# A change to a kernel

A Trainium2 kernel in raw Bass. Each change is traced through the code before it is run; then its result is given, and at the end why.

## The inputs

From the reference program:

~~~python
D_MODEL = 1024
BATCH = 1
SEQ = 512
DEPTH = 2
DEC_BATCH = 1
DEC_SEQ = 64
PAST_LEN = 256
CHUNK = 64
Q_BLOCK = 128
ROPE_THETA = 10000.0
NORM_EPS = 1e-6
NEG_INF = -1e30
A_HEADS = 8
A_D_NOPE = 64
A_D_ROPE = 32
A_D_QK = A_D_NOPE + A_D_ROPE
A_D_V = 64
A_D_CQ = 256
A_D_C = 128
A_COLS = A_D_CQ + A_D_C + A_D_ROPE
B_HEADS = 8
B_HD = 64
B_WIDTH = B_HEADS * B_HD
B_W_LORA = 64
B_A_LORA = 64
B_G_LORA = 128
B_PROJ = 3 * B_WIDTH + B_W_LORA + B_A_LORA + B_G_LORA
B_LN_EPS = 64e-5
C_HEADS = 8
C_KV_HEADS = 2
C_HD = 64
C_IDX_HEADS = 8
C_IDX_D = 64
C_TOPK = 256
C_COLS = C_HEADS * C_HD + 2 * C_KV_HEADS * C_HD + C_IDX_HEADS * C_IDX_D + C_IDX_D + C_IDX_HEADS
D_GROUPS = 4
D_WIDTH = 512
D_SPAN = 128
D_COLS = 2 * D_WIDTH
PEER_HEADS = 8
PEER_N_KEYS = 128
PEER_N_EXPERTS = PEER_N_KEYS * PEER_N_KEYS
PEER_DK = 128
PEER_TOPK = 16
PEER_BLOCK = 128
L0_IN = A_COLS + B_PROJ
L1_IN = C_COLS + D_COLS
L0_OUT_IN = A_HEADS * A_D_V + B_WIDTH
L1_OUT_IN = C_HEADS * C_HD + D_WIDTH
~~~

The reference program's inputs, by name, type and shape:

~~~text
x_prompt: float32 [1, 512, 1024]
x_sample: float32 [1, 64, 1024]
cache_a_ckv: float32 [1, 256, 128]
cache_a_krope: float32 [1, 256, 32]
state_b_wkv: float32 [1, 8, 64, 64]
state_b_shift: float32 [1, 1792]
cache_c_k: float32 [1, 256, 2, 64]
cache_c_v: float32 [1, 256, 2, 64]
cache_c_kidx: float32 [1, 256, 64]
l0_norm_mix: float32 [1024]
l0_w_in: float32 [1024, 2208]
a_q_norm: float32 [256]
a_w_uq: float32 [256, 768]
a_kv_norm: float32 [128]
a_w_ukv: float32 [128, 1024]
a_q_gain: float32 [96]
a_k_gain: float32 [96]
b_mu: float32 [1792]
b_w0: float32 [512]
b_w2: float32 [64, 512]
b_a0: float32 [512]
b_a2: float32 [64, 512]
b_g2: float32 [128, 512]
b_kk: float32 [512]
b_ka: float32 [512]
b_rk: float32 [8, 64]
b_ln_g: float32 [512]
b_ln_b: float32 [512]
l0_w_out: float32 [1024, 1024]
l0_norm_ffn: float32 [1024]
l0_peer_wq: float32 [1024, 1024]
l0_peer_keys: float32 [8, 2, 128, 64]
l0_peer_u: float32 [16384, 1024]
l0_peer_v: float32 [16384, 1024]
l1_norm_mix: float32 [1024]
l1_w_in: float32 [1024, 2376]
c_q_gain: float32 [64]
c_k_gain: float32 [64]
c_kidx_gain: float32 [64]
d_ln_g: float32 [512]
d_ln_b: float32 [512]
d_ws: float32 [4, 128, 128]
d_bs: float32 [4, 128]
l1_w_out: float32 [1024, 1024]
l1_norm_ffn: float32 [1024]
l1_peer_wq: float32 [1024, 1024]
l1_peer_keys: float32 [8, 2, 128, 64]
l1_peer_u: float32 [16384, 1024]
l1_peer_v: float32 [16384, 1024]
~~~

## The kernel

This version passes the check below. Parts that the changes do not touch are left out, as marked.

~~~python
from contextlib import ExitStack
import numpy as np
import concourse.bass as bass
from concourse import mybir
P = 128
F32 = mybir.dt.float32
U32 = mybir.dt.uint32
ALU = mybir.AluOpType
ACT = mybir.ActivationFunctionType
AX = mybir.AxisListType
D = 1024
KD = D // P
SEQ, DEC, PAST = 512, 64, 256
NT = 5
TOK = SEQ + DEC
# ... lines 16 to 19 left out
AH, ANOPE, AROPE, AQK, AV = 8, 64, 32, 96, 64
ACQ, AC = 256, 128
ACOLS = ACQ + AC + AROPE
BH, BHD, BW = 8, 64, 512
BT = 14
BPROJ = BT * P
BLN_EPS = 64e-5
DECAY = float(np.exp(-0.5))
CHK = 64
NCH = TOK // CHK
CH_, CKV, CHD = 8, 2, 64
CCOLS = 1352
DW = 512
NK = 128
PH, PK = 8, 16
# ... lines 35 to 39 left out
class Signal:
    def __init__(self, handle):
        self.h, self.base = handle, 0
    def at(self, n):
        return self.base + n
    def end(self, n):
        self.base += n
# ... lines 47 to 49 left out
    def add(self, ins):
        ins.then_inc(self.s.h, 1)
        self.n += 1
# ... lines 53 to 56 left out
class Roots:
# ... lines 58 to 74 left out
    def end(self):
        self.asked.end(self.n), self.done.end(self.n)
class Room:
    def __init__(self, flat):
        self.flat, self.at = flat, 0
    def take(self, *shape):
        n = int(np.prod(shape))
        v = self.flat[:, self.at:self.at + n]
        self.at += n
        assert self.at <= self.flat.shape[1]
        if len(shape) == 1:
            return v
        names = "abcd"[:len(shape)]
        return v.rearrange(f"p ({' '.join(names)}) -> p {' '.join(names)}", **dict(zip(names[1:], shape[1:])))
OWN = 3 * (CCOLS + 2 * DW) + 4096 + D + 83
SIDE = OWN - 2 * NT * 512
def encoder(nc, io):
    ctx = ExitStack()
    with ctx:
        def sb(stack, name, shape, dt=F32):
            return stack.enter_context(nc.sbuf_tensor(name, shape, dt))
        names = {}
        def sig(name):
            if name not in names:
                names[name] = Signal(ctx.enter_context(nc.semaphore(name)))
            return names[name]
        pairs = [ctx.enter_context(nc.psum_tensor(f"banks{i}", [P, 1024], F32)) for i in range(4)]
        bank = [pairs[i // 2][:, 512 * (i % 2):512 * (i % 2) + 512] for i in range(8)]
        X = sb(ctx, "X", [P, NT, D])
        IDN = sb(ctx, "IDN", [P, 130])
        ident = IDN[:, 0:128]
        Roots.half = IDN[:, 128:129]
        own = sb(ctx, "own", [P, OWN])
        ring = sb(ctx, "ring", [P, RING, 2 * D])
        wide = ring[:, :, :].rearrange("p r n -> p (r n)")
        side = own[:, 0:SIDE]
        done = Room(own[:, SIDE:])
# ... lines 112 to 117 stand in the diff
        def load_x(eng):
            for t in range(4):
                eng.dma_start(X[:, t, :], io["x_prompt"][0, t * P:(t + 1) * P, :]).then_inc(loaded.h, 16)
            eng.dma_start(X[0:DEC, 4, :], io["x_sample"][0]).then_inc(loaded.h, 16)
        def norm(stack, tag, gain, src_load, XN, XT, more_loads=None, place=None):
            with ExitStack() as st:
# ... lines 124 to 126 left out
                xz, sq, xn, tr, ev = (sig(n) for n in ("x_zeroed", "squares", "normed", "transposed", "evacuated"))
                nload = [0]
                roots = Roots(sig)
                with nc.Block() as block:
                    @block.sync
                    def _(sp):
                        sp.dma_start(gB[:, 0:D], gain.partition_broadcast(P)).then_inc(loaded.h, 16)
                        nload[0] += 1
                        if src_load:
                            load_x(sp)
                            nload[0] += 5
                            sp.dma_start(CST[:, :], io["cst"]).then_inc(loaded.h, 16)
                            sp.dma_start(IDN[:, :], io["idn"]).then_inc(loaded.h, 16)
# ... lines 140 to 143 left out
                    def _(act):
                        act.wait_ge(loaded.h, loaded.at(16 * nload[0]))
                        if src_load:
                            act.wait_ge(xz.h, xz.at(1))
                        for t in range(NT):
                            act.activation(junk[:, :], X[:, t, :], ACT.Square,
                                           accum_out=ss[:, t:t + 1]).then_inc(sq.h, 1)
                            act.wait_ge(sq.h, sq.base + t + 1)
                        for t in range(NT):
                            for b in range(2):
                                act.wait_ge(tr.h, tr.at(2 * t + b + 1))
                                act.activation(XT[:, 4 * b:4 * b + 4, t * P:(t + 1) * P],
                                               bank[(2 * t + b) % 4][:, :].rearrange("p (k n) -> p k n", k=4),
                                               ACT.Copy).then_inc(ev.h, 1)
                    @block.vector
                    def _(dve):
                        if src_load:
                            dve.memset(X[DEC:P, 4, :], 0.0).then_inc(xz.h, 1)
                        dve.wait_ge(loaded.h, loaded.at(16 * nload[0]))
                        asked = []
                        def mean(t):
                            dve.wait_ge(sq.h, sq.at(t + 1))
# ... lines 166 to 194 left out
        def attention(tag, rows, QT, key_of, V_of, SEL, scale, OUT, prefetch=None):
            with ExitStack() as st:
# ... lines 197 to 208 left out
                with nc.Block() as block:
# ... lines 210 to 251 left out
                    def _(dve):
# ... lines 253 to 262 left out
                        def finish(u):
                            h, j = units[u]
                            dve.wait_ge(ex.h, ex.at(u + 1))
                            dve.reciprocal(rden[:, u % 2, :], den[:, u % 3, :]).then_inc(rd.h, 1)
# ... lines 267 to 279 left out
                    def _(act):
# ... lines 281 to 289 left out
                        def copy(u):
# ... lines 291 to 295 left out
                            act.activation(ET[:, u % 2, 0:n], bank[3 + u % 2][:, 0:n], ACT.Copy).then_inc(pt.h, 1)
# ... lines 297 to 301 left out
                for s in every:
                    s.end(N)
        SH = sb(lo, "SH", [P, 3, BT])
        l0 = ExitStack()
        PA = sb(l0, "PA", [P, NT, ACOLS])
        PB = sb(l0, "PB", [P, BT, 2 + TOK])
        w_loaded = [sig(f"weights_loaded{i}") for i in range(4)]
        with ExitStack() as st:
            XT = sb(st, "XT", [P, KD, PADT])
            by, big = Room(side), Room(wide)
            W = [(by if i == 3 else big).take(KD, n) for i, n in enumerate((ACOLS, 640, 640, BPROJ - 1280))]
# ... lines 313 to 318 stand in the diff
            mm_, ev = sig("products"), sig("evacuated")
            border = sig("borders")
            with nc.Block() as block:
                @block.sync
                def _(sp):
                    sp.dma_start(SH[:, 0, :], io["shift_t"]).then_inc(border.h, 16)
                    sp.wait_ge(border.h, border.at(48))
                    sp.dma_start(io["out_b_shift_p"], SH[:, 1, :]).then_inc(stored.h, 16)
                    sp.dma_start(io["out_b_shift_s"], SH[:, 2, :]).then_inc(stored.h, 16)
                    sp.wait_ge(stored.h, stored.at(32))
# ... lines 329 to 353 left out
                def _(act):
                    n = 0
                    for t in range(NT):
                        act.wait_ge(mm_.h, mm_.at(n + 1))
                        act.activation(PA[:, t, :], bank[n % 4][:, 0:ACOLS], ACT.Copy).then_inc(ev.h, 1)
                        n += 1
                    for f in range(BT):
                        for a, b, o in ((0, SEQ, 1), (SEQ, TOK, 2)):
                            act.wait_ge(mm_.h, mm_.at(n + 1))
                            act.activation(PB[:, f, a + o:b + o], bank[n % 4][:, 0:b - a], ACT.Copy).then_inc(ev.h, 1)
                            n += 1
                @block.vector
                def _(dve):
                    dve.memset(PB[:, :, 0:1], 0.0)
                    dve.wait_ge(border.h, border.at(16))
                    dve.tensor_copy(PB[:, :, 1 + SEQ], SH[:, 0, :])
                    dve.wait_ge(ev.h, ev.at(NT + 2 * BT))
                    dve.tensor_copy(SH[:, 1, :], PB[:, :, SEQ]).then_inc(border.h, 16)
                    dve.tensor_copy(SH[:, 2, :], PB[:, :, TOK + 1]).then_inc(border.h, 16)
            for s in w_loaded:
# ... lines 374 to 380 stand in the diff
def mla(nc, io, sb, sig, bank, ident, wide, side, PA, OC, attention):
    st = ExitStack()
    big, by = Room(wide), Room(side)
    QT, KT = big.take(AH, PADT), big.take(AH, KT7 * P)
    V, MSK = by.take(KT7, AH, AV), by.take(NT, 512)
    loaded, stored, dve_chain = sig("loaded"), sig("stored"), sig("dve_chain")
    with ExitStack() as s2:
        gq, gc, gains = by.take(ACQ), by.take(AC), by.take(2, AQK)
        wuq, wukv, CQT = big.take(2, AH * AQK), big.take(AH * (ANOPE + AV)), big.take(2, PADT)
        LT = sb(s2, "LT", [P, KT7 * P])
        KRC = sb(s2, "KRC", [P, 2, AROPE])
        RT = sb(s2, "RT", [P, KT7, 32])
        CN = sb(s2, "CN", [P, NT, ACQ + AC])
        ss = sb(s2, "ssA", [P, 2, NT])
        junk = sb(s2, "junkA", [P, ACQ])
# ... lines 396 to 400 left out
        sq, cn, tr, ev = sig("squares"), sig("normed"), sig("transposed"), sig("evacuated")
# ... lines 402 to 408 left out
        with nc.Block() as block:
            @block.sync
            def _(sp):
# ... lines 412 to 416 left out
                ):
                    sp.dma_start(dst, src).then_inc(gl.h, 16)
# ... lines 419 to 424 left out
                ):
                    sp.dma_start(dst, src).then_inc(loaded.h, 16)
                sp.dma_start(MSK[:, :, :], io["mask"]).then_inc(ml.h, 16)
                sp.wait_ge(cn.h, cn.at(2 * NT))
                for t in range(4):
                    sp.dma_start(io["out_a_ckv_p"][0, t * P:(t + 1) * P, :], CN[:, t, ACQ:]).then_inc(stored.h, 16)
                    sp.dma_start(io["out_a_krope_p"][0, t * P:(t + 1) * P, :], PA[:, t, ACQ + AC:]).then_inc(stored.h, 16)
                sp.dma_start(io["out_a_ckv_s"][0], CN[0:DEC, 4, ACQ:]).then_inc(stored.h, 16)
                sp.dma_start(io["out_a_krope_s"][0], PA[0:DEC, 4, ACQ + AC:]).then_inc(stored.h, 16)
                sp.wait_ge(ml.h, ml.at(16))
                sp.wait_ge(stored.h, stored.at(160))
            @block.scalar
            def _(act):
                for t in range(NT):
                    act.activation(junk[:, :], PA[:, t, 0:ACQ], ACT.Square, accum_out=ss[:, 0, t:t + 1]).then_inc(sq.h, 1)
                    act.wait_ge(sq.h, sq.base + 2 * t + 1)
                    act.activation(junk[:, 0:AC], PA[:, t, ACQ:ACQ + AC], ACT.Square,
                                   accum_out=ss[:, 1, t:t + 1]).then_inc(sq.h, 1)
                    act.wait_ge(sq.h, sq.base + 2 * t + 2)
                for t in range(NT):
                    act.wait_ge(tr.h, tr.at(t + 1))
                    b = bank[t % 2]
                    act.activation(CQT[:, :, t * P:(t + 1) * P], b[:, 0:256].rearrange("p (k n) -> p k n", k=2),
                                   ACT.Copy).then_inc(ev.h, 1)
                    kt = t if t < 4 else 6
                    act.activation(LT[:, kt * P:(kt + 1) * P], b[:, 256:384], ACT.Copy).then_inc(ev.h, 1)
                def take(u):
                    kind, t, kt = units[u]
                    act.wait_ge(up.h, up.at(u + 1))
                    if u >= 3:
                        act.wait_ge(t2.h, t2.at(u - 2))
                    for b in range(2):
                        src = bank[2 * (u % 2) + b]
                        y = Y[:, u % 3, 4 * b:4 * b + 4, :]
                        if kind == "q":
                            ins = act.activation(y, src[:, 0:384].rearrange("p (h n) -> p h n", h=4), ACT.Copy)
                        else:
                            s4 = src[:, :].rearrange("p (h n) -> p h n", h=4)
                            act.activation(y[:, :, 0:ANOPE], s4[:, :, 0:ANOPE], ACT.Copy)
                            ins = act.activation(V[:, t, 4 * b:4 * b + 4, :], s4[:, :, ANOPE:], ACT.Copy)
                    ins.then_inc(cp.h, 1)
                def give(u):
                    kind, t, kt = units[u]
                    act.wait_ge(t2.h, t2.at(u + 1))
                    dst = QT if kind == "q" else KT
                    for b in range(2):
                        act.activation(dst[0:AQK, 4 * b:4 * b + 4, t * P:(t + 1) * P],
                                       bank[4 + 2 * (u % 2) + b][0:AQK, :].rearrange("p (h n) -> p h n", h=4),
                                       ACT.Copy).then_inc(e2.h, 1)
                act.wait_ge(loaded.h, loaded.at(16 * NL))
# ... lines 475 to 481 left out
            def _(dve):
                ch = Chain(dve, dve_chain)
                dve.wait_ge(gl.h, gl.at(64))
                dve.wait_ge(sq.h, sq.at(2 * NT))
# ... lines 486 to 492 left out
                def squares(u):
                    kind, t, kt = units[u]
# ... lines 495 to 504 left out
                dve.wait_ge(loaded.h, loaded.at(16 * NL))
# ... lines 506 to 522 left out
            def _(pe):
# ... lines 524 to 530 left out
                def lift(u):
                    kind, t, kt = units[u]
                    if u >= 2:
                        pe.wait_ge(cp.h, cp.at(u - 1))
                    for b in range(2):
                        dst = bank[2 * (u % 2) + b]
# ... lines 537 to 545 left out
                pe.wait_ge(loaded.h, loaded.at(16 * NL))
# ... lines 547 to 564 left out
def square_heads(dve, ch, y, sq, hs):
    ch(dve.tensor_tensor(sq, y, y, ALU.mult))
    ch(dve.tensor_reduce(hs, sq, AX.X, ALU.add))
def mean_heads(dve, hs, width):
    return dve.tensor_scalar(hs, hs, 1.0 / width, EPS, ALU.mult, ALU.add)
def rotate(dve, ch, y, cs, rc, rs, heads, half, done):
# ... lines 571 to 573 left out
    for a in range(2):
        ch.add(dve.tensor_tensor(rc[:, :, a, :], y4[:, :, a, :], cos.broadcast_to([P, heads, half]), ALU.mult))
        (ch if a else ch.add)(dve.tensor_tensor(rs[:, :, a, :], y4[:, :, 1 - a, :],
                                                sin.broadcast_to([P, heads, half]), ALU.mult))
    ch.add(dve.tensor_tensor(y4[:, :, 0, :], rc[:, :, 0, :], rs[:, :, 0, :], ALU.subtract))
    ins = dve.tensor_tensor(y4[:, :, 1, :], rc[:, :, 1, :], rs[:, :, 1, :], ALU.add)
    if done is None:
        ch(ins)
# ... lines 582 to 588 stand in the diff
    stackI = CST[:, 768:832]
    scanm = CST[:, 832:1408]
    loaded, stored, dve_chain = sig("loaded"), sig("stored"), sig("dve_chain")
    st = ExitStack()
    big, by = Room(wide), Room(side)
    AR, KB, VC = big.take(NCH, 4, 2, P), big.take(NCH, 4, P), big.take(NCH, 4, 64)
    BB = by.take(NCH, 4, P)
    AF = PA[:, :, :].rearrange("p t n -> p (t n)")
# ... lines 597 to 625 stand in the diff
                pool.memset(AR[:, :, :, :, :], 0.0).then_inc(zc.h, 1)
                pool.memset(BB[:, :, :, :], 0.0).then_inc(zc.h, 1)
                pool.memset(KB[:, :, :, :], 0.0).then_inc(zc.h, 1)
                pool.memset(VB[:, :, :], 0.0).then_inc(zc.h, 1)
# ... lines 630 to 706 stand in the diff
                    if p >= 2:
                        act.wait_ge(d5.h, d5.at(2 * (p - 1)))
                    for i, (dst, col) in enumerate(((T0, V_W0), (T3, V_A0))):
                        act.activation(dst[:, 0:512], bank[2 * i][:, :], ACT.Sigmoid, bias=BV[:, col + p:col + p + 1])
                        act.activation(dst[:, 512:], bank[2 * i + 1][:, 0:64], ACT.Sigmoid,
# ... lines 712 to 727 stand in the diff
                    act.activation(VC[:, 8, p, :], bank[7][:, 0:64], ACT.Copy).then_inc(vcp.h, 1)
            @block.tensor
            def _(pe):
                def lora(p):
                    w = slice(p * P, (p + 1) * P)
                    if p >= 1:
                        pe.wait_ge(zg.h, zg.at(3 * p))
                    for i, (lhs, rhs) in enumerate(((W2A[:, 0, w], LW), (W2A[:, 1, w], LW), (G2[:, w], LG))):
# ... lines 736 to 751 stand in the diff
                    pe.wait_ge(vb.h, vb.at(2 * p + 2))
                    pe.wait_ge(d5.h, d5.at(2 * p + 2))
                    for c in range(NCH):
# ... lines 755 to 765 stand in the diff
        cut = lambda buf, n, first=0: [buf[:, first + 512 * i:first + 512 * i + 512] for i in range(n)]
        doubles = lambda buf, first: buf[:, first:first + 1024].rearrange("p (q a n) -> p q a n", q=4, a=2)
        more = cut(MORE, 13) + cut(side, 5, by.at) + cut(CST, 1, 832)
        lanes = [(XF, 2560, cut(XF, 1, 4608) + more[0:9]),
                 (PF, 0, cut(PF, 10, 2048)),
                 (AF, 0, more[9:])]
        class Work:
            def __init__(self, lane):
                buf, first, slabs = lanes[lane]
                self.M1 = doubles(buf, first)
                self.M2 = doubles(buf, first + 1024)
# ... lines 777 to 792 left out
        st_sig, y_sig = sig("state_stored"), sig("y_blocks")
# ... lines 794 to 807 left out
        def pe_stage(pe, c, k):
# ... lines 809 to 831 left out
            elif k == 6:
                four(pe, b[0], w.D4, w.D4T)
                for p in range(4):
                    m = pe.transpose(b[1][:, p * P:(p + 1) * P], KB[:, c, p, :], ident)
            elif k == 7:
                m = four(pe, b[0], w.D8T, w.W2)
            elif k == 8:
                for p in range(4):
                    m = pe.transpose(b[1][:, p * P:(p + 1) * P], w.W1[:, p, :], ident)
            elif k == 9:
                m = four(pe, b[0], w.O, w.WT)
            elif k == 10:
                m = four(pe, b[1], w.NT, w.W1)
            elif k in (11, 12):
                m = four(pe, b[(k + 1) % 2], w.NT, w.W2)
            elif k == 13:
# ... lines 848 to 854 stand in the diff
                    m = pe.matmul(o, w.M2[:, p, 0, :], VC[:, c, p, :], start=False, stop=True)
            elif k == 14:
                m = four(pe, b[1], w.W2, TMP, 64)
            elif k == 15:
                for p in range(4):
                    o = b[1][:, p * 64:(p + 1) * 64]
# ... lines 861 to 863 left out
                    pe.matmul(o, AR[:, c, p, 1, :], ST[:, p, :], start=True, stop=False)
# ... lines 865 to 883 left out
        def dve_stage(dve, ch, c, k):
# ... lines 885 to 923 left out
            elif k == 15:
                ch(tt(ST[:, :, :], v64(b[1]), ST[:, :, :], ALU.add))
                tt(ST[:, :, :], ST[:, :, :], PC[:, c, :].unsqueeze(2).broadcast_to([P, 4, 64]),
                   ALU.mult).then_inc(st_sig.h, 1)
                ch(dve.tensor_reduce(ys[:, 0, :], v64(b[0]), AX.X, ALU.add))
                ch(dve.tensor_scalar(ys[:, 0, :], ys[:, 0, :], 1.0 / BHD, None, ALU.mult))
                tt(w.YC, v64(b[0]), ys[:, 0, :].unsqueeze(2).broadcast_to([P, 4, 64]),
                   ALU.subtract).then_inc(taken[lane].h, 2)
# ... lines 932 to 936 left out
            else:
                for p in range(4):
                    ins = dve.tensor_scalar(w.YQ[:, p, :], b[1][:, p * 64:(p + 1) * 64], BV[:, V_LG + p:V_LG + p + 1],
                                            BV[:, V_LB + p:V_LB + p + 1], ALU.mult, ALU.add)
# ... lines 941 to 944 left out
                o = OBT[:, :, c * 64:c * 64 + 64]
                ch(tt(o, o, w.YQ, ALU.add))
                ch(tt(o, o, G[:, :, c * 64:c * 64 + 64], ALU.mult))
                return
            ins.then_inc(taken[lane].h, parts)
        zs = sig("state_zeroed")
        wl = [sig(f"weights_loaded{i}") for i in range(2)]
        first_out = Room(wide).take(KD, D)
# ... lines 953 to 959 stand in the diff
                           made[(last - 1) % LANES].at(count(last - 1, 15) + 1))
                sp.wait_ge(stored.h, stored.at(16))
                sp.dma_start(ST[:, :, :], io["wkv_t"]).then_inc(loaded.h, 16)
                wv = io["l0_w_out"].rearrange("(k p) n -> p k n", p=P)
                for i in (1, 0):
                    k = slice(4 * i, 4 * i + 4)
                    sp.dma_start(first_out[:, k, :], wv[:, k, :]).then_inc(wl[i].h, 16)
                sp.wait_ge(st_sig.h, st_sig.at(NCH))
                sp.dma_start(io["out_b_wkv_s"], ST[:, :, :]).then_inc(stored.h, 16)
                sp.wait_ge(stored.h, stored.at(32))
            @block.tensor
            def _(pe):
                pe.wait_ge(zs.h, zs.at(2))
# ... lines 973 to 979 left out
            def _(pool):
                for c in range(NCH):
                    roots.give(pool, c, ys[:, 1, :])
            @block.vector
            def _(dve):
                ch = Chain(dve, dve_chain)
                dve.memset(ST[:, :, :], 0.0).then_inc(zs.h, 1)
# ... lines 987 to 996 stand in the diff
        for lane in range(LANES):
# ... lines 998 to 1004 stand in the diff
GROUPS = [(j, h) for j, (layer, t) in enumerate(PASSES) for h in range(4 if t == 4 else PH)]
NG = len(GROUPS)
S_ALL = NG * SLOTS
ENDS = [SLOTS * (1 + max(g for g in range(NG) if GROUPS[g][0] == j)) for j in range(len(PASSES))]
def of_slot(s):
    return PASSES[GROUPS[s // SLOTS][0]]
# ... lines 1011 to 1022 left out
class Experts:
    def __init__(self, io, sig, bank, ident, X, XN, QP, KB, ring, take):
        self.io, self.bank, self.ident = io, bank, ident
        self.X, self.XN, self.QP, self.KB, self.ring = X, XN, QP, KB, ring
# ... lines 1027 to 1031 left out
        self.OH, self.SEL, self.EF = take([2, PK, PK]), take([2, PK]), take([PK])
# ... lines 1033 to 1040 left out
        self.v_tensor, self.v_vector, self.summed = sig("v_on_tensor"), sig("v_on_vector"), sig("sums_added")
# ... lines 1042 to 1056 left out
    def act_copy(self, act, g):
# ... lines 1058 to 1060 left out
        act.activation(self.SC.rearrange("p a n -> p (a n)"), self.bank[0][:, 0:2 * NK],
                       ACT.Copy).then_inc(self.copied.h, 1)
    def act_exp(self, act, g):
        act.wait_ge(self.best.h, g + 1)
        act.activation(self.GX, self.BS, ACT.Exp, bias=self.NM, accum_out=self.GS[:, 0:1]).then_inc(self.exped.h, 1)
    def dve_route(self, dve, ch, g):
        SC, SW, TS, TI, TF, CA, CW, BS, BP, BQ, BF, OH, SEL, GS = (
# ... lines 1068 to 1169 left out
    def dve_sum(self, dve, j):
# ... lines 1171 to 1175 left out
        for half in range(2):
            q = slice(512 * half, 512 * half + 512)
            dve.tensor_tensor(self.X[0:n, t, q], self.bank[1 + half][0:n, :], self.X[0:n, t, q],
                              ALU.add).then_inc(self.summed.h, 1)
    def act_pair(self, act, s):
# ... lines 1181 to 1187 left out
        for i in range(2):
            act.activation(self.WG[:, par, k + i:k + i + 1], self.HG[:, par, k + i:k + i + 1], ACT.Copy,
                           scale=self.GT[:, g % 3, k + i:k + i + 1]).then_inc(self.weights.h, 1)
        on, cols = (self.FOLD, DEC) if of_slot(s)[1] == 4 else (self.ident, P)
        for i in range(2):
# ... lines 1193 to 1198 left out
            act.activation(self.DG[:, n % 4, 0:cols], on, ACT.Copy,
                           scale=self.WG[:, par, k + i:k + i + 1]).then_inc(self.diagonals.h, 1)
    def pe_weigh(self, pe, s):
# ... lines 1202 to 1206 left out
        first, final = (next(i for i in order if not on_vector(i)) for order in (tile, reversed(tile)))
# ... lines 1208 to 1242 left out
class Layer1:
    def __init__(self, io, sig, banks, ident, X, XN, QP, experts, own, keep, tiles, base, plan, before):
        self.io, self.banks, self.ident, self.X, self.XN, self.QP, self.ex = io, banks, ident, X, XN, QP, experts
        self.tiles, self.before, self.nt = tiles, before, len(tiles)
# ... lines 1247 to 1252 left out
        at = [0]
# ... lines 1254 to 1259 left out
        self.PC = cut(own, nt * CCOLS, [nt, CCOLS])
# ... lines 1261 to 1264 left out
        at[0] = 3 * (CCOLS + 2 * DW)
# ... lines 1266 to 1393 left out
        self.end = self.todo["act"][-1][0]
# ... lines 1395 to 1397 left out
        self.at = {}
# ... lines 1399 to 1414 left out
    def slab(self, pe, s):
        sl = (self.sl0, self.sl1)[s % 2]
# ... lines 1417 to 1420 left out
        io, nt, b = self.io, self.nt, self.banks
# ... lines 1422 to 1477 left out
    def pe(self, pe, kind, *key):
        b, ident, nt = self.banks, self.ident, self.nt
# ... lines 1480 to 1566 left out
    def act(self, act, kind, *key):
# ... lines 1568 to 1577 left out
        elif kind == "xt":
            w, i, half = key
            src = b.get(act, self.at["turn", w, i, half]).rearrange("p (k n) -> p k n", k=4)
            if w == 0:
                dst = self.QP[:, self.tiles[i], 4 * half:4 * half + 4, :]
            else:
                act.wait_ge(self.st.h, self.st.at(self.stores()))
                dst = self.XQ[:, 4 * half:4 * half + 4, i * P:(i + 1) * P]
# ... lines 1586 to 1596 left out
        elif kind == "heads":
# ... lines 1598 to 1607 left out
            else:
                kt, ikt, c = (self.KT, self.IKT, t) if t < 4 else (self.KTs, self.IKTs, 2)
# ... lines 1610 to 1833 left out
class Layer0:
    def __init__(self, io, sig, banks, ident, X, XN, QP, experts, side, late, OC, OBT, plan):
        self.io, self.banks, self.ident, self.X, self.XN, self.QP, self.ex = io, banks, ident, X, XN, QP, experts
        self.OC, self.OBT, self.before = OC, OBT, None
# ... lines 1838 to 1849 left out
        self.sq, self.mn, self.rt, self.xn, self.sl0, self.sl1, self.hs_, self.xd, self.qz = (span(n) for n in counts)
# ... lines 1851 to 1884 left out
        self.at = {}
# ... lines 1886 to 1895 left out
    def slab(self, pe, s):
        sl = (self.sl0, self.sl1)[s % 2]
# ... lines 1898 to 1914 left out
    def pe(self, pe, kind, *key):
        b, ident = self.banks, self.ident
# ... lines 1917 to 2015 left out
def tail(nc, io, sb, sig, bank, ident, half, X, own, ring, OC, OBT):
    st = ExitStack()
    XN = sb(st, "XN", [P, NT, D])
    QP = sb(st, "QP", [P, NT, PH, P])
    KB = sb(st, "KY", [P, PH + 1, 2 * NK])
    keep = sb(st, "keep", [P, 2048 + 512 + 4 + NT * 64 + 3 * CHD])
# ... lines 2022 to 2025 left out
    xl, tr, ot, mm_, ad, sq, mn, rt, xn, xt, qm, ev = (sig(n) for n in (
# ... lines 2027 to 2029 left out
    stored, xz = sig("outputs_stored"), sig("x_zeroed")
    k0 = keep[:, :]
    KT = k0[:, 0:1024].rearrange("p (a n) -> p a n", a=2)
    IKT = k0[:, 1024:1536]
# ... lines 2034 to 2039 left out
    def take(shape, dt=F32):
        named[0] += 1
        v = sb(st, f"route{named[0]}", [P] + shape, dt)
        return v[tuple(slice(None) for _ in range(len(shape) + 1))]
# ... lines 2044 to 2299 left out
    ins = {k: a[k] for k in _AS_THEY_ARE}
# ... lines 2301 to 2314 left out
    arrays, io = {}, {}
# ... lines 2316 to 2318 left out
        io[name] = nc.dram_tensor(f"in_{name}", v.shape, mybir.dt.from_np(v.dtype), kind="ExternalInput").ap()
# ... lines 2320 to 2324 left out
    for name, _ in _OUTS:
# ... lines 2326 to 2332 left out
~~~

## The check

Each version is built for the chip and then run in the instruction-level simulator with its race detector on. The run must end, and the outputs must be finite and agree with the reference within bounds. A version can fail by a data race, a semaphore race, a deadlock, NaN or inf, wrong values, a read of memory that it has not written, or a refusal by the build. The simulator fills memory that was never written with NaN and refuses most reads of bytes that still belong to an earlier tile.

## Change 1, to the kernel above

~~~diff
--- before.py
+++ after.py
@@ -112,6 +112,8 @@
         OC, OBT = done.take(NT, 512), done.take(4, PADT)
         lo = ExitStack()
         CST = sb(lo, "CST", [P, 1408])
+        BV = sb(lo, "BV", [P, V_MU + BT])
+        bv = sig("vectors_loaded")
         dve_chain = sig("dve_chain")
         loaded = sig("loaded")
         stored = sig("stored")
@@ -313,6 +315,7 @@
             wv = io["l0_w_in"].rearrange("(k p) n -> p k n", p=P)
             CW = [(0, ACOLS), (ACOLS, ACOLS + 640), (ACOLS + 640, ACOLS + 1280), (ACOLS + 1280, ACOLS + BPROJ)]
             def load_w(sp):
+                sp.dma_start(BV[:, :], io["bvec"]).then_inc(bv.h, 16)
                 for i, (a, b) in enumerate(CW):
                     sp.dma_start(W[i], wv[:, :, a:b]).then_inc(w_loaded[i].h, 16)
             norm(st, "a", io["l0_norm_mix"], True, X, XT, load_w, place=by.take)
@@ -374,7 +377,7 @@
                 s.end(16)
             mm_.end(NT + 2 * BT), ev.end(NT + 2 * BT), border.end(48), stored.end(32)
         mla(nc, io, sb, sig, bank, ident, wide, side, PA, OC, attention)
-        rwkv(nc, io, sb, sig, bank, CST, IDN, wide, side, PA, PB, OBT, X)
+        rwkv(nc, io, sb, sig, bank, CST, BV, IDN, wide, side, PA, PB, OBT, X)
         l0.close()
         lo.close()
         tail(nc, io, sb, sig, bank, ident, IDN[:, 128:129], X, own, ring, OC, OBT)
@@ -582,7 +585,7 @@
     else:
         ins.then_inc(done.h, 1)
 V_W0, V_A0, V_KK, V_KA, V_RK, V_LG, V_LB, V_MU = 0, 4, 8, 12, 16, 20, 24, 28
-def rwkv(nc, io, sb, sig, bank, CST, IDN, wide, side, PA, PB, OBT, X):
+def rwkv(nc, io, sb, sig, bank, CST, BV, IDN, wide, side, PA, PB, OBT, X):
     ident, eps = IDN[:, 0:128], IDN[:, 129:130]
     onesbd, maskSI, mask16, maskO, mask16L = (
         CST[:, 0:128], CST[:, 128:384], CST[:, 384:512], CST[:, 512:640], CST[:, 640:768])
@@ -597,29 +600,43 @@
     PC = sb(st, "PCe", [P, NCH, 4])
     XV = X[:, :, :].rearrange("p t d -> p (t d)").rearrange("p (s n) -> p s n", s=8)
     G = XV[:, 0:4, :]
+    PF = PB[:, :, :].rearrange("p f n -> p (f n)")
     with ExitStack() as s2:
         XS = sb(s2, "XS", [P, 8, TOK])
         here, more = Room(side[:, by.at:]), Room(AF)
         W2A, VB = here.take(2, BW), here.take(NCH, P)
-        BV, oka = here.take(V_MU + BT), here.take(4)
+        oka, omu, SEL = here.take(4), here.take(BT), here.take(40)
         G2 = sb(s2, "G2", [P, BW])
         T3N = sb(s2, "T3N", [P, TOK])
-        T4, T5, T0N = (more.take(TOK) for _ in range(3))
+        T4 = more.take(NCH, CHK + 1)
+        T5, T0N = more.take(TOK), more.take(TOK)
         T1, T2 = XV[:, 4, 0:TOK], XV[:, 5, 0:TOK]
-        T0S, T3S = (XV[:, 6, 0:TOK], T0N[:, :]), (XV[:, 7, 0:TOK], T3N[:, :])
-        LW, LG = XS[:, 6, :], XS[:, 7, :]
-        sh, tn, za, zg, zc, d1, e1, d2, sp1, d4, sp2, d5, vb, vm, vcp = (sig(n) for n in (
-            "shifted", "lora_in", "lora_out", "gates_taken", "zeroed", "summed", "exps", "kk_squared", "kk_sums",
-            "bonus_in", "bonus_sums", "bonus_done", "v_blocks", "v_turned", "v_copied"))
-        rt = sig("kk_norms")
+        T0S, T3S = (XV[:, 6, 0:TOK], T0N), (XV[:, 7, 0:TOK], T3N[:, :])
+        KN, RIN = PB[:, 12, 0:TOK], PB[0:8, 13, 0:TOK]
+        SELT = PB[0:8, 4, 0:512]
+        LW, LG = OBT[:, 2, 0:TOK], OBT[:, 3, 0:TOK]
+        chunks = lambda x: x.rearrange("p (c n) -> p c n", c=NCH)
+        KF, RF, VF = 4, 0, 8
+        slots = {12: LW, 13: LG}
+        slots |= {KF + p: XS[:, p, :] for p in range(4)}
+        slots |= {RF + p: XS[:, 4 + p % 2, :] for p in range(4)}
+        slots |= {VF + p: XS[:, 6 + p % 2, :] for p in range(4)}
+        mixed = [12, 13, 4, 5, 6, 7] + [f + p for p in range(4) for f in (RF, VF)]
+        bv = sig("vectors_loaded")
+        om, fs, sh, ks, tn, za, zg, zc = (sig(n) for n in (
+            "mix_ready", "scaled", "shifted", "k_shifted", "lora_in", "lora_out", "gates_taken", "zeroed"))
+        sl, stt, stc, d2, sp1, rt, ri, bc, kt = (sig(n) for n in (
+            "heads_marked", "marks_turned", "marks_copied", "kk_squared", "kk_sums", "kk_norms", "norms_inverted",
+            "norms_spread", "kk_taken"))
+        d1, e1, d4, sp2, d5, vb, vm, vcp = (sig(n) for n in (
+            "summed", "exps", "bonus_in", "bonus_sums", "bonus_done", "v_blocks", "v_turned", "v_copied"))
         with nc.Block() as block:
             @block.sync
             def _(sp):
                 sp.wait_ge(zc.h, zc.at(1))
-                for dst, src in ((W2A[0:64, 0, :], io["b_w2"]), (W2A[64:P, 1, :], io["b_a2"]), (G2[:, :], io["b_g2"]),
-                                 (BV[:, :], io["bvec"])):
+                for dst, src in ((W2A[0:64, 0, :], io["b_w2"]), (W2A[64:P, 1, :], io["b_a2"]), (G2[:, :], io["b_g2"])):
                     sp.dma_start(dst, src).then_inc(loaded.h, 16)
-                sp.wait_ge(loaded.h, loaded.at(64))
+                sp.wait_ge(loaded.h, loaded.at(48))
             @block.gpsimd
             def _(pool):
                 pool.memset(W2A[:, :, :], 0.0).then_inc(zc.h, 1)
@@ -630,77 +647,78 @@
             @block.vector
             def _(dve):
                 ch = Chain(dve, dve_chain)
-                def shift(slot, ft):
-                    x = XS[:, slot, :]
-                    ch.add(dve.tensor_tensor(x[:, 0:SEQ], PB[:, ft, 0:SEQ], PB[:, ft, 1:SEQ + 1], ALU.subtract))
-                    ch(dve.tensor_tensor(x[:, SEQ:], PB[:, ft, SEQ + 1:TOK + 1], PB[:, ft, SEQ + 2:], ALU.subtract))
-                    mu = BV[:, V_MU + ft:V_MU + ft + 1]
-                    ch.add(dve.scalar_tensor_tensor(x[:, 0:SEQ], x[:, 0:SEQ], mu, PB[:, ft, 1:SEQ + 1], ALU.mult, ALU.add))
-                    ch(dve.scalar_tensor_tensor(x[:, SEQ:], x[:, SEQ:], mu, PB[:, ft, SEQ + 2:], ALU.mult, ALU.add))
-                def blocks(dst, in0, in1, scalar=None):
+                def shift(f):
+                    x = slots[f]
+                    dve.wait_ge(fs.h, fs.at(2 * mixed.index(f) + 2))
+                    mu = BV[:, V_MU + f:V_MU + f + 1]
+                    ch.add(dve.scalar_tensor_tensor(x[:, 0:SEQ], PB[:, f, 0:SEQ], mu, x[:, 0:SEQ], ALU.mult, ALU.add))
+                    return dve.scalar_tensor_tensor(x[:, SEQ:], PB[:, f, SEQ + 1:TOK + 1], mu, x[:, SEQ:], ALU.mult, ALU.add)
+                def blocks(dst, a, b, scalar=None):
                     for h in range(2):
                         q = slice(64 * h, 64 * h + 64)
                         o = dst[q, :, 64 * h:64 * h + 64]
-                        a = in0[q, :].rearrange("p (c n) -> p c n", c=NCH)
-                        b = in1[q, :].rearrange("p (c n) -> p c n", c=NCH)
                         if scalar is None:
-                            ch.add(dve.tensor_tensor(o, a, b, ALU.mult))
+                            ch.add(dve.tensor_tensor(o, a[q], b[q], ALU.mult))
                         else:
-                            ch.add(dve.scalar_tensor_tensor(o, a, scalar, b, ALU.mult, ALU.mult))
-                dve.wait_ge(loaded.h, loaded.at(64))
-                def ahead(i, p):
-                    if p < 4:
-                        shift(3 * (p % 2) + i, 4 * i + p)
-                shift(6, 12)
-                shift(7, 13)
-                dve.engine_nop().then_inc(sh.h, 1)
-                ch(dve.tensor_scalar(oka[:, :], BV[:, V_KA:V_KA + 4], -1.0, 1.0, ALU.mult, ALU.add))
-                for i in range(3):
-                    ahead(i, 0)
+                            ch.add(dve.scalar_tensor_tensor(o, a[q], scalar, b[q], ALU.mult, ALU.mult))
+                dve.wait_ge(bv.h, bv.at(16))
+                dve.tensor_scalar(omu, BV[:, V_MU:V_MU + BT], -1.0, 1.0, ALU.mult, ALU.add).then_inc(om.h, 1)
+                dve.tensor_scalar(oka, BV[:, V_KA:V_KA + 4], -1.0, 1.0, ALU.mult, ALU.add).then_inc(om.h, 1)
+                ch(dve.memset(SEL, 0.0))
+                for h in range(2):
+                    dve.tensor_copy(SEL[:, h::10], onesbd[:, 64 * h:64 * h + 1].broadcast_to([P, 4])).then_inc(sl.h, 1)
+                for f in (12, 13):
+                    shift(f).then_inc(sh.h, 1)
                 for p in range(4):
-                    R, K, V = (XS[:, 3 * (p % 2) + i, :] for i in range(3))
+                    shift(KF + p).then_inc(ks.h, 1)
+                ch.add(shift(RF))
+                ch.add(shift(VF))
+                ch.add(dve.memset(T4[:, :, 0:1], 1.0))
+                dve.wait_ge(zc.h, zc.at(5))
+                for p in range(4):
+                    R, K, V = slots[RF + p], slots[KF + p], slots[VF + p]
                     T0, T3 = T0S[p % 2], T3S[p % 2]
                     dve.wait_ge(zg.h, zg.at(3 * p + 2))
-                    ch(dve.tensor_tensor_scan(T1, scanm, T0, 0.0, ALU.mult, ALU.add))
-                    dve.tensor_tensor(T2, T1, T0, ALU.subtract).then_inc(d1.h, 1)
-                    ahead(0, p + 1)
-                    ahead(1, p + 1)
-                    dve.wait_ge(e1.h, e1.at(3 * p + 3))
-                    ch(dve.tensor_scalar(T1, K, BV[:, V_KK + p:V_KK + p + 1], None, ALU.mult))
-                    dve.tensor_tensor(T2, T1, T1, ALU.mult).then_inc(d2.h, 1)
+                    dve.wait_ge(dve_chain.h, dve_chain.at(ch.n))
+                    dve.tensor_tensor_scan(T1, scanm, T0, 0.0, ALU.mult, ALU.add).then_inc(d1.h, 1)
                     if p == 0:
-                        dve.wait_ge(zc.h, zc.at(5))
-                    blocks(AR[:, :, p, 1, :], R, T4)
-                    ch(dve.tensor_copy(PC[:, :, p], T4[:, 63:TOK:64]))
+                        dve.wait_ge(rt.h, rt.at(1))
+                        dve.reciprocal(RIN, RIN).then_inc(ri.h, 1)
                     if p >= 1:
                         dve.wait_ge(vm.h, vm.at(p))
                     for h in range(2):
                         q = slice(64 * h, 64 * h + 64)
-                        ins = dve.tensor_copy(VB[q, :, 64 * h:64 * h + 64], V[q, :].rearrange("p (c n) -> p c n", c=NCH))
-                        ins.then_inc(vb.h, 1)
-                    dve.wait_ge(rt.h, rt.at(p + 1))
-                    ch(dve.reciprocal(T2, T2))
-                    ch(dve.tensor_tensor(T1, T1, T2, ALU.mult))
-                    blocks(AR[:, :, p, 0, :], T1, T0, -1.0)
-                    ch(dve.tensor_scalar(T2, T3, BV[:, V_KA + p:V_KA + p + 1], oka[:, p:p + 1], ALU.mult, ALU.add))
+                        dve.tensor_copy(VB[q, :, 64 * h:64 * h + 64], chunks(V)[q]).then_inc(vb.h, 1)
+                    if p < 3:
+                        ch.add(shift(RF + p + 1))
+                        ch.add(shift(VF + p + 1))
+                    dve.wait_ge(kt.h, kt.at(2 * p + 1))
+                    dve.wait_ge(bc.h, bc.at(p + 1))
+                    ch.add(dve.tensor_tensor(KN[:, 0:512], KN[:, 0:512], bank[6][:, :], ALU.mult))
+                    ch.add(dve.tensor_tensor(KN[:, 512:], KN[:, 512:], bank[7][:, 0:64], ALU.mult))
+                    dve.wait_ge(kt.h, kt.at(2 * p + 2))
                     ch.add(dve.tensor_tensor(K, K, T2, ALU.mult))
-                    ch(dve.tensor_tensor(T3, T1, T3, ALU.mult))
-                    blocks(BB[:, :, p, :], T3, T5)
-                    blocks(KB[:, :, p, :], K, T5)
-                    dve.wait_ge(dve_chain.h, dve_chain.at(ch.n))
+                    ch(dve.tensor_tensor(T3, KN, T3, ALU.mult))
+                    dve.wait_ge(e1.h, e1.at(2 * p + 2))
+                    blocks(AR[:, :, p, 0, :], chunks(KN), T4[:, :, 0:CHK], -1.0)
+                    blocks(AR[:, :, p, 1, :], chunks(R), T4[:, :, 1:])
+                    ch.add(dve.tensor_copy(PC[:, :, p], T4[:, :, CHK]))
                     dve.scalar_tensor_tensor(T1, R, BV[:, V_RK + p:V_RK + p + 1], K, ALU.mult, ALU.mult).then_inc(d4.h, 1)
-                    ahead(2, p + 1)
+                    blocks(BB[:, :, p, :], chunks(T3), chunks(T5))
+                    blocks(KB[:, :, p, :], chunks(K), chunks(T5))
                     dve.wait_ge(sp2.h, sp2.at(p + 1))
                     dve.tensor_tensor(OBT[:, p, 0:512], bank[6][:, :], V[:, 0:512], ALU.mult).then_inc(d5.h, 1)
                     dve.tensor_tensor(OBT[:, p, 512:TOK], bank[7][:, 0:64], V[:, 512:], ALU.mult).then_inc(d5.h, 1)
                     dve.wait_ge(d5.h, d5.at(2 * p + 2))
                     dve.wait_ge(vb.h, vb.at(2 * p + 2))
+                dve.wait_ge(dve_chain.h, dve_chain.at(ch.n))
                 dve_chain.end(ch.n)
             @block.scalar
             def _(act):
-                act.wait_ge(sh.h, sh.at(1))
-                act.activation(LW[0:64, :], LW[0:64, :], ACT.Tanh).then_inc(tn.h, 1)
-                act.activation(LG, LG, ACT.Sigmoid).then_inc(tn.h, 1)
+                def first(f):
+                    x, keep = slots[f], omu[:, f:f + 1]
+                    act.activation(x[:, 0:SEQ], PB[:, f, 1:SEQ + 1], ACT.Copy, scale=keep).then_inc(fs.h, 1)
+                    act.activation(x[:, SEQ:], PB[:, f, SEQ + 2:], ACT.Copy, scale=keep).then_inc(fs.h, 1)
                 def lora_out(p):
                     T0, T3 = T0S[p % 2], T3S[p % 2]
                     act.wait_ge(za.h, za.at(p + 1))
@@ -712,16 +730,42 @@
                                        bias=BV[:, col + p:col + p + 1]).then_inc(zg.h, 1)
                     act.activation(G[:, p, 0:512], bank[4][:, :], ACT.Copy)
                     act.activation(G[:, p, 512:TOK], bank[5][:, 0:64], ACT.Copy).then_inc(zg.h, 1)
+                act.wait_ge(om.h, om.at(2))
+                for f in (12, 13, 4, 5):
+                    first(f)
+                act.wait_ge(sh.h, sh.at(2))
+                act.activation(LW[0:64, :], LW[0:64, :], ACT.Tanh).then_inc(tn.h, 1)
+                act.activation(LG, LG, ACT.Sigmoid).then_inc(tn.h, 1)
+                for f in (6, 7):
+                    first(f)
+                for p in range(4):
+                    act.wait_ge(ks.h, ks.at(p + 1))
+                    if p >= 2:
+                        act.wait_ge(sp1.h, sp1.at(p - 1))
+                    act.activation((KN, T2)[p % 2], slots[KF + p], ACT.Square,
+                                   scale=BV[:, V_KK + p:V_KK + p + 1]).then_inc(d2.h, 1)
+                    if p == 1:
+                        first(RF)
+                        first(VF)
                 lora_out(0)
+                act.wait_ge(stt.h, stt.at(1))
+                act.activation(SELT, bank[7][0:8, :], ACT.Copy).then_inc(stc.h, 1)
+                act.wait_ge(sp1.h, sp1.at(4))
+                act.activation(RIN[:, 0:512], bank[6][0:8, :], ACT.Sqrt, bias=eps[0:8])
+                act.activation(RIN[:, 512:], bank[7][0:8, 0:64], ACT.Sqrt, bias=eps[0:8]).then_inc(rt.h, 1)
                 for p in range(4):
+                    if p >= 1:
+                        act.wait_ge(d5.h, d5.at(2 * p))
+                    act.activation(KN, slots[KF + p], ACT.Copy,
+                                   scale=BV[:, V_KK + p:V_KK + p + 1]).then_inc(kt.h, 1)
+                    act.activation(T2, T3S[p % 2], ACT.Identity, bias=oka[:, p:p + 1],
+                                   scale=BV[:, V_KA + p:V_KA + p + 1]).then_inc(kt.h, 1)
                     act.wait_ge(d1.h, d1.at(p + 1))
-                    act.activation(T0S[p % 2], T2, ACT.Exp, scale=-DECAY).then_inc(e1.h, 1)
-                    act.activation(T4[:, :], T1, ACT.Exp, scale=-DECAY).then_inc(e1.h, 1)
-                    act.activation(T5[:, :], T1, ACT.Exp, scale=DECAY).then_inc(e1.h, 1)
-                    act.wait_ge(sp1.h, sp1.at(p + 1))
-                    act.activation(T2[:, 0:512], bank[6][:, :], ACT.Sqrt, bias=eps)
-                    act.activation(T2[:, 512:], bank[7][:, 0:64], ACT.Sqrt, bias=eps).then_inc(rt.h, 1)
+                    act.activation(T4[:, :, 1:], chunks(T1), ACT.Exp, scale=-DECAY).then_inc(e1.h, 1)
+                    act.activation(T5, T1, ACT.Exp, scale=DECAY).then_inc(e1.h, 1)
                     if p + 1 < 4:
+                        first(RF + p + 1)
+                        first(VF + p + 1)
                         lora_out(p + 1)
                     act.wait_ge(vm.h, vm.at(p + 1))
                     act.activation(VC[:, 0:8, p, :], bank[6][:, :].rearrange("p (c n) -> p c n", c=8), ACT.Copy)
@@ -736,16 +780,29 @@
                         pe.matmul(bank[2 * i][:, :], lhs, rhs[:, 0:512], start=True, stop=True)
                         m = pe.matmul(bank[2 * i + 1][:, 0:64], lhs, rhs[:, 512:], start=True, stop=True)
                     m.then_inc(za.h, 1)
+                pe.wait_ge(sl.h, sl.at(2))
+                for p in range(4):
+                    m = pe.transpose(bank[7][0:8, p * P:(p + 1) * P], SEL[:, 8 * p:8 * p + 8], ident)
+                m.then_inc(stt.h, 1)
+                pe.wait_ge(loaded.h, loaded.at(48))
                 pe.wait_ge(tn.h, tn.at(2))
                 lora(0)
+                pe.wait_ge(stc.h, stc.at(1))
+                for p in range(4):
+                    pe.wait_ge(d2.h, d2.at(p + 1))
+                    sq = (KN, T2)[p % 2]
+                    pe.matmul(bank[6][0:8, :], SEL[:, 8 * p:8 * p + 8], sq[:, 0:512], start=(p == 0), stop=(p == 3))
+                    pe.matmul(bank[7][0:8, 0:64], SEL[:, 8 * p:8 * p + 8], sq[:, 512:], start=(p == 0),
+                              stop=(p == 3)).then_inc(sp1.h, 1)
+                pe.wait_ge(ri.h, ri.at(1))
                 for p in range(4):
                     if p + 1 < 4:
                         lora(p + 1)
                     if p >= 1:
                         pe.wait_ge(vcp.h, vcp.at(p))
-                    pe.wait_ge(d2.h, d2.at(p + 1))
-                    pe.matmul(bank[6][:, :], onesbd, T2[:, 0:512], start=True, stop=True)
-                    pe.matmul(bank[7][:, 0:64], onesbd, T2[:, 512:], start=True, stop=True).then_inc(sp1.h, 1)
+                    t = SELT[:, p * P:(p + 1) * P]
+                    pe.matmul(bank[6][:, :], t, RIN[:, 0:512], start=True, stop=True)
+                    pe.matmul(bank[7][:, 0:64], t, RIN[:, 512:], start=True, stop=True).then_inc(bc.h, 1)
                     pe.wait_ge(d4.h, d4.at(p + 1))
                     pe.matmul(bank[6][:, :], onesbd, T1[:, 0:512], start=True, stop=True)
                     pe.matmul(bank[7][:, 0:64], onesbd, T1[:, 512:], start=True, stop=True).then_inc(sp2.h, 1)
@@ -755,11 +812,10 @@
                         m = pe.matmul(bank[6 + c // 8][:, (c % 8) * 64:(c % 8) * 64 + 64], VB[:, c, :], stackI,
                                       start=True, stop=True)
                     m.then_inc(vm.h, 1)
-        rt.end(4)
-        loaded.end(64), zc.end(5), sh.end(1), tn.end(2), za.end(4), zg.end(12), d1.end(4), e1.end(12), d2.end(4)
-        sp1.end(4), d4.end(4), sp2.end(4), d5.end(8), vb.end(8), vm.end(4), vcp.end(4)
+        bv.end(16), om.end(2), fs.end(28), sh.end(2), ks.end(4), tn.end(2), za.end(4), zg.end(12), zc.end(5)
+        sl.end(2), stt.end(1), stc.end(1), d2.end(4), sp1.end(4), rt.end(1), ri.end(1), bc.end(4), kt.end(8)
+        d1.end(4), e1.end(8), d4.end(4), sp2.end(4), d5.end(8), vb.end(8), vm.end(4), vcp.end(4), loaded.end(48)
     with ExitStack() as s2:
-        BV = sb(s2, "BV2", [P, V_MU + BT])
         XF = X[:, :, :].rearrange("p t d -> p (t d)")
         PF = PB[:, :, :].rearrange("p f n -> p (f n)")
         MORE = sb(s2, "chunk_more", [P, 13 * 512])
@@ -848,7 +904,7 @@
                 if c:
                     pe.wait_ge(st_sig.h, st_sig.at(c))
                 if c == last:
-                    pe.wait_ge(loaded.h, loaded.at(32))
+                    pe.wait_ge(loaded.h, loaded.at(16))
                 for p in range(4):
                     o = b[0][:, p * 64:(p + 1) * 64]
                     pe.matmul(o, AR[:, c, p, 0, :], ST[:, p, :], start=True, stop=False)
@@ -953,7 +1009,6 @@
         with nc.Block() as block:
             @block.sync
             def _(sp):
-                sp.dma_start(BV[:, :], io["bvec"]).then_inc(loaded.h, 16)
                 sp.wait_ge(st_sig.h, st_sig.at(last))
                 sp.dma_start(io["out_b_wkv_p"], ST[:, :, :]).then_inc(stored.h, 16)
                 sp.wait_ge(made[(last - 1) % LANES].h,
@@ -987,10 +1042,9 @@
                 dve.memset(OBT[:, :, TOK:PADT], 0.0)
                 dve.memset(YB, 0.0).then_inc(zs.h, 1)
                 dve.wait_ge(zs.h, zs.at(2))
-                dve.wait_ge(loaded.h, loaded.at(16))
                 for c, k in turns:
                     if (c, k) == (last, 15):
-                        dve.wait_ge(loaded.h, loaded.at(32))
+                        dve.wait_ge(loaded.h, loaded.at(16))
                     dve_stage(dve, ch, c, k)
                 dve_chain.end(ch.n)
         roots.end()
@@ -998,7 +1052,7 @@
             n = len(range(lane, NCH, LANES)) * PRODUCTS
             made[lane].end(n), taken[lane].end(2 * n)
         y_sig.end(NCH)
-        loaded.end(32), stored.end(32), zs.end(2), st_sig.end(NCH)
+        loaded.end(16), stored.end(32), zs.end(2), st_sig.end(NCH)
     st.close()
 SETS = ((0, 1, 4), (2, 3))
 PASSES = [(layer, t) for layer in range(2) for half in SETS for t in half]
~~~

### Trace

1. The diff, hunk by hunk.
- Encoder: `BV` ([P, 42]) moves to the outer stack `lo`, with the new signal `vectors_loaded`. `load_w` now issues its DMA.
- `rwkv` takes `BV`. `here` drops it and gains `omu` (14) and `SEL` (40).
- `T4` becomes [9, 65]. `KN`, `RIN` and `SELT` lie in PB rows 12, 13 and 4; `LW`, `LG` lie in OBT rows 2 and 3. The `slots` map is new.
- Sync waits for three loads (48).
- Vector: a two-part `shift`, `SEL`, and norms taken per head through banks 6 and 7.
- Scalar: `first`, the squares loop, `SELT` copy, `Sqrt` into `RIN`, then the p loop.
- Tensor: transposes of `SEL` into bank 7, accumulation in banks 6 and 7, then the spread.
- `end` counts change; `BV2` and its load go, and `loaded` counts fall from 32 to 16.

2. BV. Does every reader see the DMA finish? Vector runs `dve.wait_ge(bv.h, bv.at(16))` before both `om` increments, and Scalar runs `act.wait_ge(om.h, om.at(2))` before any scale or bias from BV. One DMA of 16 meets one wait of 16, then `bv.end(16)`. The second block reads the same BV on Vector, unchanged. Closed.

3. Space. OWN = 3*(1352+1024)+4096+1024+83 = 12331, and SIDE = 12331-5120 = 7211. `BB` takes 4608 and leaves 2603. `here` takes 1024+1152+4+14+40 = 2234, so it fits. AF has 5*416 = 2080; 585+576+576 = 1737 fits. The outer BV costs 168 bytes a partition; the full total cannot be formed from the printed lines.

4. Is the `SEL` pattern legal and ordered? `SEL[:, h::10]` on 40 columns gives 0,10,20,30 and 1,11,21,31, four each, matching `broadcast_to([P, 4])`. The memset goes through `ch`, and the two copies raise `sl` to 2. Tensor waits `sl.at(2)` before transposing [128, 8] slices into bank 7 partitions 0 to 7, columns up to 512. That fits one bank.

5. Does the `fs` numbering match Scalar's order? `mixed` is 12,13,4,5,6,7,0,8,1,9,2,10,3,11. Scalar issues 12,13,4,5, then 6,7, then 0,8 inside the squares loop at p=1, then p+1 pairs. Vector asks 2, 4, 6, 8, 10, 12, 14, 16 and last 28. The counts agree, and `fs.end(28)` agrees.

6. Do the reused rows still hold live data? KN (PB row 12) is first written after `ks.at(1)`, which Vector raises after both halves of shift 12. PB rows 4 and 13 are rewritten after all `ks` waits, so shift reads are finished. `LW` (OBT row 2) is overwritten by the bonus product at p=2, after `sp2.at(3)`; Tensor issues that matmul after `lora(3)`. The Trainium skill's TensorE page says matmuls start and end in program order, so these reads are over. Closed.

7. Can the R and V slots be overwritten early? At p=1 Scalar's `first(RF + 2)` writes XS row 4. At the top of that trip Scalar has waited `d5.at(2)`, raised after R and V of p=0 were used. At p=2 it has waited `d5.at(4)`. Closed.

8. Start of the block, run by hand. Vector raises om=2, sl=2. Scalar does `first` for 12,13,4,5: fs=8. Vector shifts 12 and 13 (needs 2, 4): sh=2, then shifts 4 and 5: ks=2. Scalar passes `sh.at(2)`, does Tanh and Sigmoid: tn=2, and `first` 6, 7: fs=12. Vector shifts 6, 7: ks=4.

9. Scalar's squares loop. p=0 writes KN: d2=1. p=1 writes T2: d2=2, then `first(RF)`, `first(VF)`: fs=16. p=2: `act.wait_ge(ks.h, ks.at(p + 1))` needs 3 and passes. Then `if p >= 2: act.wait_ge(sp1.h, sp1.at(p - 1))` needs sp1=1, to protect KN from being rewritten. Who raises sp1?

10. Only Tensor's squares loop does: `stop=(p == 3)).then_inc(sp1.h, 1)`. Tensor's order is: wait `sl.at(2)`, four transposes and `stt` = 1, wait `loaded.at(48)`, wait `tn.at(2)`, `lora(0)` and `za` = 1, then `pe.wait_ge(stc.h, stc.at(1))`, and only then the loop that raises sp1. Is stc raised before Scalar reaches p=2?

11. `stc` has one increment: `act.activation(SELT, bank[7][0:8, :], ACT.Copy).then_inc(stc.h, 1)`. In Scalar's program it stands after the whole squares loop and after `lora_out(0)`. So Scalar at p=2 needs sp1 >= 1, Tensor needs stc >= 1 before any sp1, and Scalar gives stc only after p=2 and p=3. Nothing else raises either signal in this block, and both bases only move by `end`. The cycle closes.

12. Do the other engines break it? Sync finishes its three loads once zc is 1. GpSimd only does memsets. Vector does shift 0 and shift 8 (fs 14 and 16, both met), sets the T4 column, passes zc=5, then waits `zg.at(2)`. That is raised by `lora_out(0)`, behind the stuck loop. Vector is blocked too, with no path to sp1 or stc.

13. Could a race come before that point? Scalar's T2 write at p=1 has no earlier reader in this block. The bank 7 transposes are untouched by Scalar or Vector before stt; `lora(0)` uses banks 0 to 5. The LW Tanh follows sh=2. G2 and W2A reads follow `loaded.at(48)`. None is seen.

14. Later trips, briefly. RIN and `SELT` would be read after `ri` and `stc`; KN's rewrite waits `d5.at(2 * p)`. The second block's `loaded` counts fall to 16 with one DMA left. These places are not reached, and the `loaded` count itself is consistent.

15. Weighing. The cycle between Scalar (sp1 before stc) and Tensor (stc before sp1) depends on program order alone, so it holds on every schedule, and no earlier fault appears in the printed lines. The forecast is a stop in the first rwkv block, with Scalar waiting for sp1=1, Tensor for stc=1 and Vector for the gates.

Verdict before the run: it deadlocks (chance of passing: 2 in 100).

### Result

The version deadlocked.

~~~text
DeadlockException: Deadlock detected!
simulate(): machine quiescent with 6 timeline(s) still parked — deadlock:
  Core 0: ACT waits for PE, PE waits for ACT.
  Core 0: ACT is stuck at I-2601 (Activation, kernel.py:745): kk_sums (Sem145) is 0 and must be >= 1. PE I-2705 (Matmult, kernel.py:795) would add 1, but comes 2 instructions after I-2703, where PE is stuck; 3 more instructions would add to it.
  Core 0: PE is stuck at I-2703 (EventSemaphore, just before kernel.py:794): marks_copied (Sem143) is 0 and must be >= 1. ACT I-2613 (Activation, kernel.py:752) would add 1, but comes 9 instructions after I-2601, where ACT is stuck.
  Core 0: SP is stuck at I-2816 (EventSemaphore, just before kernel.py:1013): barrier_Pool_Activation_PE_DVE_SP_release (Sem97) is 0 and must be >= 1. PL I-2819 (EventSemaphore, just before kernel.py:74) would add 4, but comes 1 instruction after I-2818, where PL is stuck; 2 more instructions would add to it.
  Core 0: PL is stuck at I-2818 (EventSemaphore, just before kernel.py:74): barrier_Pool_Activation_PE_DVE_SP_gather (Sem96) is 1 and must be >= 4. ACT I-2809 (Drain, just before kernel.py:938) would add 1, but comes 77 instructions after I-2601, where ACT is stuck; 10 more instructions would add to it.
  Core 0: DVE is stuck at I-2434 (EventSemaphore, just before kernel.py:683): gates_taken (Sem139) is 0 and must be >= 2. ACT I-2607 (Activation, kernel.py:729) would add 1, but comes 4 instructions after I-2601, where ACT is stuck; 11 more instructions would add to it.
~~~

## Trying a fix

Steps 9 to 11 already found this. ACT at I-2601 is the p=2 square needing `kk_sums` (`sp1`) >= 1; PE at I-2703 needs `marks_copied` (`stc`) >= 1. The repair must copy `SELT` before p=2, yet after `ks.at(1)`, since PB row 4 feeds `shift(4)`.

~~~diff
--- before.py
+++ after.py
@@ -746,9 +746,9 @@
                                    scale=BV[:, V_KK + p:V_KK + p + 1]).then_inc(d2.h, 1)
                     if p == 1:
+                        act.wait_ge(stt.h, stt.at(1))
+                        act.activation(SELT, bank[7][0:8, :], ACT.Copy).then_inc(stc.h, 1)
                         first(RF)
                         first(VF)
                 lora_out(0)
-                act.wait_ge(stt.h, stt.at(1))
-                act.activation(SELT, bank[7][0:8, :], ACT.Copy).then_inc(stc.h, 1)
                 act.wait_ge(sp1.h, sp1.at(4))
                 act.activation(RIN[:, 0:512], bank[6][0:8, :], ACT.Sqrt, bias=eps[0:8])
~~~

At p=1 Scalar holds `ks.at(2)`, so PB row 4 is free, and `stt` needs only `sl`. Tensor then gets `stc` and raises `sp1`, which frees p=2. Counts and space stay unchanged. The risk is what the deadlock hid: Scalar reads `T3S` into `T2` without waiting on its own `zg`, and Vector reads `KN` for `T3` with one instruction between. The later waits close without a cycle, so a pass is likelier than not. Chance of passing: 74 in 100.

The patched version failed with a data race.

~~~text
RaceCondition: Single-core race (core 0)
READ(X) without proper synchronization with prior op WRITE(X) which is Activation instruction #236, but this READ is only synchronized with Activation instructions through #233.
Prior Instruction I-2610 : ACT Activation out=[dt.float32@X_set+4480:[[5120, 128], [1, 512]]] in=[dt.float32@banks1_set:[[1024, 128], [1, 512]], dt.float32@BV_set+4:[[42, 128], [1, 1]], 1, 0] func=ActivationFunctionType.Sigmoid 
Current Instruction I-2618 : ACT Activation out=[dt.float32@X_set+3200:[[5120, 128], [1, 576]]] in=[dt.float32@X_set+4480:[[5120, 128], [1, 576]], dt.float32@own_set+6784:[[12331, 128], [1, 1]], dt.float32@BV_set+12:[[42, 128], [1, 1]], 0] func=ActivationFunctionType.Identity  update:S[kk_taken]++1
~~~

### A second try, on top of the first

The first fault is gone: Scalar passed p=2, and a race it hid now shows. I-2618 is the p=0 `Identity` that writes `T2` from `T3S[0]`. It reads X from 4480 (`XV` row 7), half of which I-2610, Activation #236, wrote in `lora_out(0)`. Scalar's waits since then order it only through #233. The `sp1` waits come from the squares and none covers `zg`, so queue order alone stands between the write and the read. The change moved this product from Vector, which waited `zg`, to Scalar. Scalar must wait `zg.at(3 * p + 2)`, which the second `T3` half raises and which covers the first. The same slip stands on Vector: `ch(dve.tensor_tensor(T3, KN, T3, ALU.mult))` reads `KN` after two `ch.add` writes with no chain wait. The second write must become `ch(...)`.

~~~diff
--- before.py
+++ after.py
@@ -696,5 +696,5 @@
                     dve.wait_ge(bc.h, bc.at(p + 1))
                     ch.add(dve.tensor_tensor(KN[:, 0:512], KN[:, 0:512], bank[6][:, :], ALU.mult))
-                    ch.add(dve.tensor_tensor(KN[:, 512:], KN[:, 512:], bank[7][:, 0:64], ALU.mult))
+                    ch(dve.tensor_tensor(KN[:, 512:], KN[:, 512:], bank[7][:, 0:64], ALU.mult))
                     dve.wait_ge(kt.h, kt.at(2 * p + 2))
                     ch.add(dve.tensor_tensor(K, K, T2, ALU.mult))
@@ -759,4 +759,5 @@
                     act.activation(KN, slots[KF + p], ACT.Copy,
                                    scale=BV[:, V_KK + p:V_KK + p + 1]).then_inc(kt.h, 1)
+                    act.wait_ge(zg.h, zg.at(3 * p + 2))
                     act.activation(T2, T3S[p % 2], ACT.Identity, bias=oka[:, p:p + 1],
                                    scale=BV[:, V_KA + p:V_KA + p + 1]).then_inc(kt.h, 1)
~~~

Scalar itself raised the awaited `zg` counts in `lora_out(p)`, so the wait adds no cycle. `ch` adds the same one increment as `ch.add`, so `ch.n` and all end counts stand. `T1`, `T2`, `T4`, `T5`, `VB` and the slots are each rewritten after a wait that reaches the earlier use through another engine. What remains is a hazard or a wrong value that this race hid, or one in the left-out lines, so a pass is likely but not sure. Chance of passing: 82 in 100.

The patched version passed the check.

The run confirms that the three places together pass; the patched version was not run on a chip. Only the added `zg` wait answers the reported race. The `KN` hunk was not tested alone, and that `ch` waits where `ch.add` does not rests partly on left-out lines of `Chain`. The second try calls the part of `XV` row 7 that I-2610 wrote a half; the message shows 512 of the 576 columns. The patch cures both faults. It gives up some freedom: Scalar holds `first(RF)` until the marks are turned, and Vector finishes `KN` before `K` times `T2`.

## Why change 1 failed

The deadlock is decided by program order: an increment that stands behind its own engine's wait cannot release that wait. Before the change no `SELT` existed, and Tensor made the sums of each p with `onesbd`, after a wait for `d2` and, from p=1 on, one for `vcp`.

The first try's run showed a second fault. Its rule is that a place in one engine's queue is not a completion: an instruction that reads what the same engine wrote needs a wait that covers the write or an explicit drain. The Trainium skill's VectorE page states this for two consecutive Vector instructions and for a ScalarE accumulator output used as the next scale. Before the change the read of `T3` stood on Vector, behind `dve.wait_ge(zg.h, zg.at(3 * p + 2))`, and the product in `T1` came through `ch`.

A chip would hang on the first fault too: the Trainium skill's "Debugging Trainium Hangs" names unsatisfiable semaphore waits as a cause, and its TensorE page calls Scalar a strict FIFO. No chip run is shown.

The trace in hindsight. The forecast was right, and steps 9 to 11 decided it. The message also confirms step 12's claim that Vector waits for `zg` at 2. Step 5's scaled counts (8, 12, 16, and 28 at the end) recount correctly. The failing run never reached the places of step 14. The first try's run got as far as Scalar's p=0 products in the trips that step 14 treats briefly, and found there a race that the step does not examine: Scalar's read of `T3S[p % 2]` after `lora_out`. Nor does the step examine Vector's read of `KN` after its second product, where the patched version adds order that no run tested alone. No step of the finding rested on left-out lines.

To carry over. When a change adds a handshake in both directions between two engines, write each engine's waits and increments in program order, and check that the increment one side needs does not stand behind a wait that the other side releases only after its own wait for that increment, including waits guarded by a later loop trip such as `p >= 2`. When a change moves a read to the engine that made the data, check that a wait covering the write stands before it, since the old wait stayed behind on the other engine.
